# A change to a kernel

A Trainium2 kernel in Tile. Each change is traced through the code before it is run; then its result is given, and at the end why.

## The inputs

From the reference program:

~~~python
D_MODEL = 1024
BATCH = 1
SEQ = 1024
DEPTH = 1
DEC_BATCH = 1
DEC_SEQ = 32
PAST_LEN = 1024
CHUNK = 64
D_ATT = D_MODEL // 2
D_SSM = D_MODEL // 2
D_MIX = D_ATT + D_SSM
N_HEADS = D_ATT // 64
HEAD_DIM = 64
SSM_GROUP = 16
N_SSM_GROUPS = D_SSM // SSM_GROUP
STATE_DIM = 64
Q_BLOCK = 128
EPS = 1e-6
D_IN = 4 * D_ATT + 2 * D_SSM
kernel_name = 'hymba_s5_stickbreaking_stream_step'
~~~

The reference program's inputs, by name, type and shape:

~~~text
x_prompt: float32 [1, 1024, 1024]
x_sample: float32 [1, 32, 1024]
cache_k: float32 [1, 1, 1024, 8, 64]
cache_v: float32 [1, 1, 1024, 8, 64]
state_ssm_re: float32 [1, 1, 32, 64]
state_ssm_im: float32 [1, 1, 32, 64]
ln_g: float32 [1, 1024]
w_in: float32 [1, 1024, 3072]
ssm_a_re: float32 [1, 32, 64]
ssm_a_im: float32 [1, 32, 64]
ssm_log_dt: float32 [1, 32]
ssm_b_re: float32 [1, 32, 64, 16]
ssm_b_im: float32 [1, 32, 64, 16]
ssm_c_re: float32 [1, 32, 16, 64]
ssm_c_im: float32 [1, 32, 16, 64]
ssm_d: float32 [1, 512]
w_glu: float32 [1, 512, 512]
b_glu: float32 [1, 512]
g_att: float32 [1, 512]
g_ssm: float32 [1, 512]
w_out: float32 [1, 1024, 1024]
final_g: float32 [1024]
~~~

## The kernel

This version passes the check below. Parts that the changes do not touch are left out, as marked.

~~~python
import math
from contextlib import ExitStack
import concourse.bass as bass
import concourse.tile as tile
from concourse import mybir
from concourse._compat import with_exitstack
F32 = mybir.dt.float32
F32R = mybir.dt.float32r
BF = mybir.dt.bfloat16
I32 = mybir.dt.int32
AF = mybir.ActivationFunctionType
OP = mybir.AluOpType
D = 1024
TP = 1024
TS = 32
T = TP + TS
H = 8
KT = D // 128
EPS = 1e-6
TC = [(0, 256), (256, 384), (640, 416)]
# ... lines 21 to 26 stand in the diff
CW = 1057
RATIO = (0.55, 1.1, 1.1, 1.1, 1.1, 1.1, 1.1, 0.7)
VIRT = 1500.0
@with_exitstack
def hymba_step(ctx, tc, xT, xn, w_in, ln_g, kcT, vc, w_glu, b_glu, w_out, g_att, g_ssm, final_g,
               prm, h0, bmat, cvec, cbd, dsk, consts_in,
               y_out, kT_out, vT_out, st_out):
    nc = tc.nc
    const = ctx.enter_context(tc.tile_pool(name="const", bufs=1))
    big = ctx.enter_context(tc.tile_pool(name="big", bufs=1))
    wst = ctx.enter_context(tc.tile_pool(name="wst", bufs=2))
    dram = ctx.enter_context(tc.tile_pool(name="dram", bufs=1, space=bass.MemoryType.DRAM))
    psum = ctx.enter_context(tc.tile_pool(name="psum", bufs=1, space=bass.MemoryType.PSUM))
    ctx.enter_context(tc.manual_schedule())
    def pt(tag, n):
        return psum.tile([128, 512], F32, name=tag, tag=tag, bufs=n)
    def p_pj():
        return pt("pj", 2)
# ... lines 45 to 48 left out
    def p_pv():
        return pt("pv", 1)
    def act(out, in_, f=AF.Copy, **kw):
        nc.scalar.activation(out, in_, f, **kw)
    def tt(out, a, b, op, eng=None):
        (eng or nc.vector).tensor_tensor(out, a, b, op)
    def ts(out, a, s1, s2, o1, o2=None, eng=None):
        if o2 is None:
            (eng or nc.vector).tensor_scalar(out, a, s1, None, o1)
        else:
            (eng or nc.vector).tensor_scalar(out, a, s1, s2, o1, o2)
    lng = const.tile([128, KT], F32, name="lng")
    nc.sync.dma_start(lng, ln_g)
    xh = big.tile([128, KT, T], F32R, name="xh")
    xl = big.tile([128, KT, T], F32R, name="xl")
    raw_t, hi_t, lo_t = {}, {}, {}
    NWC = 24
    def w_load(ci):
        r = wst.tile([128, KT // 2, 128], F32, name="w_raw", bufs=1)
        nc.scalar.dma_start(r, w_in[ci // 2][:, KT // 2 * (ci % 2):KT // 2 * (ci % 2 + 1)])
        raw_t[ci] = r
    def w_split(ci, eng=None):
        if ci % 2 == 0:
            hi_t[ci // 2] = wst.tile([128, KT, 128], F32R, name="w_hi")
            lo_t[ci // 2] = wst.tile([128, KT, 128], F32R, name="w_lo")
        c = slice(KT // 2 * (ci % 2), KT // 2 * (ci % 2 + 1))
        h, l = hi_t[ci // 2][:, c], lo_t[ci // 2][:, c]
        act(h, raw_t[ci])
        tt(l, raw_t.pop(ci), h, OP.subtract, eng or nc.gpsimd)
    U0, GS0, Q0 = 0, 4, 8
# ... lines 79 to 85 left out
    mhalf = const.tile([128, 1], F32, name="mhalf")
    nc.vector.memset(mhalf, -0.5)
    gatt = const.tile([128, 4], F32, name="gatt")
    gssm = const.tile([128, 4], F32, name="gssm")
    bglu = const.tile([128, 4], F32, name="bglu")
    rsA = const.tile([128, 9], F32, name="rsA")
    rsS = const.tile([128, 9], F32, name="rsS")
    Q = {}
    def open_pair0():
        p0 = ctx.enter_context(tc.tile_pool(name="p0", bufs=1))
# ... lines 96 to 107 left out
        Q["sqA"] = p0.tile([128, T], F32, name="sqA")
    qB, kB, kL, vS = {}, {}, {}, {}
    kvst = ctx.enter_context(tc.tile_pool(name="kvst", bufs=2))
# ... lines 111 to 122 stand in the diff
        a_ = const.tile([128, 9], F32, name="sums1")
        b_ = const.tile([128, 9], F32, name="sums2")
        nc.vector.memset(s_, 1.0)
        for b in range(9):
            n = min(128, T - 128 * b)
            nc.tensor.matmul(pp[:n, b:b + 1], sq[:, 128 * b:128 * b + n], ones,
                             start=True, stop=True)
        nc.vector.tensor_copy(s_[:, 0:8], pp[:, 0:8])
        nc.vector.tensor_copy(s_[0:TS, 8:9], pp[0:TS, 8:9])
        rsqrt(rs, s_, 1.0 / 512, a_, b_)
    s2 = ExitStack()
    ss = s2.enter_context(tc.tile_pool(name="ss", bufs=1))
    pin = ss.tile([128, 3, 16], F32, name="pin")
    nc.sync.dma_start(pin, prm)
    xTr = xT.rearrange("(k p) t -> p k t", p=128)
    rsx = const.tile([128, T], F32, name="rsx")
    xin = tc.tile_pool(name="xin", bufs=1, side="right")
    xp = xin.__enter__()
    xr = {}
    def x_load(i):
        t0, n = TC[i]
        xr[i] = xp.tile([128, KT, n], F32, name=f"xr{i}")
        for k in range(0, KT, 4):
            nc.sync.dma_start(xr[i][:, k:k + 4], xTr[:, k:k + 4, t0:t0 + n])
    def x_split(i, k):
        t0, n = TC[i]
        c = xh[:, k, t0:t0 + n]
        act(c, xr[i][:, k], scale=lng[:, k:k + 1])
        nc.vector.scalar_tensor_tensor(xl[:, k, t0:t0 + n], xr[i][:, k], lng[:, k:k + 1], c,
# ... lines 152 to 168 stand in the diff
            nc.tensor.matmul(ps[:m, b:b + 1], sq[:, 0, 128 * b:128 * b + m], ones, start=True, stop=True)
            if m < 128:
                nc.vector.tensor_copy(rst[:m, 1, b0 + b:b0 + b + 1], ps[:m, b:b + 1])
                nb_ = b
            else:
                nb_ = b + 1
# ... lines 175 to 187 stand in the diff
        t0, n = TC[0]
        if h == 0:
            xr[0] = xp.tile([128, KT, n], F32, name="xr0")
        nc.scalar.dma_start(xr[0][:, c], xTr[:, c, t0:t0 + n])
# ... lines 192 to 194 left out
    nc.sync.dma_start(ident, consts_in[:, 0:128])
    cst = xp.tile([128, 160], F32, name="cst")
    nc.sync.dma_start(cst, consts_in[:, 128:288])
    nc.sync.dma_start(gatt, g_att)
    nc.sync.dma_start(gssm, g_ssm)
    nc.sync.dma_start(bglu, b_glu)
    nc.vector.memset(rst[:, 1], 1.0)
    for h in range(2):
        raw_t[h] = w0[:, 4 * h:4 * h + 4]
    for h in range(2):
        w_split(h, nc.vector)
        for k in range(4 * h, 4 * h + 4):
# ... lines 207 to 214 stand in the diff
            f[0] -= 1
        while later and later[0][0] <= 0:
            later.pop(0)[1]()
    def proj(ci, evac, bank=p_pj):
        wh, wl = hi_t.pop(ci), lo_t.pop(ci)
        for i, (t0, n) in enumerate(TC):
            ps = bank()
            for k in range(KT):
                for a, b, f in ((wh, xh, 0), (wh, xl, 1), (wl, xh, 2)):
                    nc.tensor.matmul(ps[:, :n], a[:, k], b[:, k, t0:t0 + n],
                                     start=(k == 0 and f == 0), stop=(k == KT - 1 and f == 2))
                if i < 2 and k == 4 and ci + 1 < NWC:
                    w_split(2 * ci + 2 + i)
                if k == 1 and i and 2 * ci + 2 + i < 2 * NWC:
                    w_load(2 * ci + 2 + i)
                yield 3 * (n + 6) / 2.4
                run_later()
            evac(i, t0, n, ps)
        yield 0.0
# ... lines 234 to 237 left out
    def flush():
        while later:
            run_later()
    def split_q(p, st):
        def evac(i, t0, n, ps):
            m = min(n, TP - t0)
            c = slice(t0, t0 + m)
# ... lines 245 to 248 left out
            tt(qa[64:128, c], qo[0:64, :m], qa[0:64, c], OP.subtract)
            tt(qb[0:64, c], qo[64:128, :m], qb[64:128, c], OP.subtract)
            if m < n:
                for hh in range(2):
                    r = slice(64 * hh, 64 * hh + 64)
                    s = 32 * (2 * (p % 2) + hh)
                    act(Q["BDh"][r, p, s:s + 32], qo[r, m:n])
                    tt(Q["BDl"][r, p, s:s + 32], qo[r, m:n], Q["BDh"][r, p, s:s + 32], OP.subtract)
        return evac
    def split_k(p, st):
        def evac(i, t0, n, ps):
            m = min(n, TP - t0)
            c = slice(t0, t0 + m)
            ko = scaled(i, t0, n, ps, st)
            nc.sync.dma_start(kT_out[p * 128:(p + 1) * 128, t0:t0 + n], ko[:, :n])
            ka, kb, kl = Q["K"], kB[p % 2], kL[p % 2]
# ... lines 265 to 274 left out
    def split_v(p, st):
        def evac(i, t0, n, ps):
            vo = scaled(i, t0, n, ps, st)
            nc.sync.dma_start(vT_out[p * 128:(p + 1) * 128, t0:t0 + n], vo[:, :n])
            def fin():
# ... lines 280 to 290 left out
            later.append([5, fin])
        return evac
    def stack_v(dst, src):
        for hh in range(2):
            act(dst[:, :, 192 * hh:192 * hh + 64], src[:, :, 64 * hh:64 * hh + 64])
        for hh in range(2):
            tt(dst[:, :, 64 + 64 * hh:128 + 64 * hh], src[:, :, 64 * hh:64 * hh + 64],
               dst[:, :, 192 * hh:192 * hh + 64], OP.subtract)
    def drain(g):
        for _ in g:
            pass
    def wout_gen():
        for k in range(KT):
            for c in (slice(0, 512), slice(512, 1024)):
                r = wst.tile([128, 512], F32, name="w_raw", bufs=1)
                nc.scalar.dma_start(r, w_out[:, k, c])
                yield 900.0
                act(xh[:, k, c], r)
                tt(xl[:, k, c], r, xh[:, k, c], OP.subtract, nc.gpsimd)
                yield 900.0
    with ExitStack() as s1:
        Y1 = {}
        def open_y1():
            nc.vector.tensor_copy(identb, ident)
            nc.vector.tensor_copy(maskb, cst)
            xin.__exit__(None, None, None)
            y1 = s1.enter_context(tc.tile_pool(name="y1", bufs=1, side="right"))
            Y1["y"] = y1.tile([128, 4, T], F32, name="y_nat")
            Y1["sq"] = y1.tile([128, T], F32, name="sqS")
# ... lines 320 to 331 stand in the diff
            n_p[0] += 1
            return P[:, n_p[0] - 1]
        gp = nc.gpsimd
        def stt(out, a, sc, b_, o1, o2):
            nc.vector.scalar_tensor_tensor(out, a, sc, b_, o1, o2)
        def exp_(out, x, t1, t2):
            ts(t1, x, 1.4426950408889634, MAGIC, OP.mult, OP.add, gp)
            ts(t1, t1, MAGIC, -126.0, OP.subtract, OP.max, gp)
            ts(t1, t1, 127.0, None, OP.min, None, gp)
            ts(t2, t1, -0.693359375, None, OP.mult, None, gp)
            tt(t2, t2, x, OP.add, gp)
            ts(out, t1, 2.12194440e-4, None, OP.mult, None, gp)
            tt(t2, t2, out, OP.add, gp)
            ts(out, t2, 1.0 / 5040, 1.0 / 720, OP.mult, OP.add, gp)
            for i in range(5, -1, -1):
                tt(out, out, t2, OP.mult, gp)
                ts(out, out, 1.0 / math.factorial(i), None, OP.add, None, gp)
            ts(t1, t1, 127.0, 8388608.0, OP.add, OP.mult, gp)
            ki = ss.tile([128, 16], I32, name="ki")
            gp.tensor_copy(ki, t1)
            tt(out, out, ki.bitcast(F32), OP.mult, gp)
        hpi = ss.tile([128, 1], F32, name="hpi")
        nc.vector.memset(hpi, math.pi / 2)
        def sincos(s_out, c_out, u, t1):
# ... lines 356 to 368 stand in the diff
        m8, ph, pl, p8 = pv(), pv(), pv(), pv()
        PWn = ss.tile([128, 16, 9], F32, name="PWn")
        are, aim, ldt = pin[:, 0], pin[:, 1], pin[:, 2]
        dt, mag, ang, fr, fi, w1, w2, w3, phi, den, x1, x2, sn, cs_, ar1 = [pv() for _ in range(15)]
        def params_a():
            exp_(dt, ldt, w1, w2)
            tt(ang, aim, dt, OP.mult, gp)
            ts(w1, ang, 1.0 / (2 * math.pi), MAGIC, OP.mult, OP.add, gp)
            ts(w1, w1, MAGIC, None, OP.subtract, None, gp)
            c1 = 6.28125
            c2 = 0.0019350051879882812
            c3 = 2 * math.pi - c1 - c2
            for c in (c1, c2, c3):
                ts(w2, w1, -c, None, OP.mult, None, gp)
                tt(ang, ang, w2, OP.add, gp)
            ts(phi, ang, 1.0 / (2 * math.pi), 0.5, OP.mult, OP.min, gp)
            ts(phi, phi, -0.5, None, OP.max, None, gp)
            tt(w3, are, dt, OP.mult, gp)
            exp_(mag, w3, w1, w2)
            tt(m8, mag, mag, OP.mult, gp)
            tt(m8, m8, m8, OP.mult, gp)
            tt(m8, m8, m8, OP.mult, gp)
            ts(p8, phi, 8.0, None, OP.mult, None, gp)
            ts(w1, p8, MAGIC, MAGIC, OP.add, OP.subtract, gp)
            tt(p8, p8, w1, OP.subtract, gp)
            ts(ph, p8, MAGIC / 4096, MAGIC / 4096, OP.add, OP.subtract, gp)
# ... lines 395 to 400 stand in the diff
            tt(den, x1, x2, OP.add)
            nc.vector.reciprocal(den, den)
            sincos(sn, cs_, phi, x1)
# ... lines 404 to 410 stand in the diff
                cm(PW[:, 0, :, s + 1:2 * s + 1], PW[:, 1, :, s + 1:2 * s + 1],
# ... lines 412 to 417 stand in the diff
            tt(x2, ai1, aim, OP.mult)
            tt(sn, ai1, are, OP.mult)
            tt(cs_, ar1, aim, OP.mult)
            tt(x1, x1, x2, OP.add)
# ... lines 422 to 477 stand in the diff
                for a in range(4):
# ... lines 479 to 484 stand in the diff
                nc.tensor.matmul(o, W[:, 0, a].rearrange("p j c -> p (j c)"), cb[:, 0, a],
                                 start=True, stop=False)
                nc.tensor.matmul(o, W[:, 1, a].rearrange("p j c -> p (j c)"), cb[:, 1, a],
# ... lines 488 to 493 stand in the diff
               dst[rr, 8 * m:8 * m + 8][:, None, :].to_broadcast([32, 16, 8]), OP.mult)
# ... lines 495 to 506 stand in the diff
            def evac(i, t0, n, ps):
                mm = min(n, TP - t0)
                for a, e, c in ((0, mm, t0 // 8), (mm, n, 129)):
                    if e > a:
                        tt(uj[:, :, c:c + (e - a) // 8], ps[:, a:e].rearrange("p (n j) -> p j n", j=8),
                           rsx[:, t0 + a:t0 + e].rearrange("p (n j) -> p j n", j=8), OP.mult)
                if i == 2:
# ... lines 514 to 528 stand in the diff
                for r in range(2):
                    for g2 in range(2):
                        nc.tensor.matmul(pb[g2 * 64:g2 * 64 + 64, r * NCH:(r + 1) * NCH],
# ... lines 532 to 571 stand in the diff
                for a in (a0, a0 + 1):
                    for g2 in range(2):
                        g = 2 * a + g2
                        o = py[g2][:, (a - a0) * NCH:(a - a0 + 1) * NCH]
                        r = slice(64 * g2, 64 * g2 + 64)
                        nc.tensor.matmul(o, Tg[:, :, g], U[:, g], start=True, stop=False)
                        for ri in range(2):
                            nc.tensor.matmul(o, V[r, ri, a].rearrange("p i c -> p (i c)"),
                                             S[r, ri, a, 0:NCH], start=False, stop=(ri == 1))
# ... lines 581 to 592 stand in the diff
                tg = Y1["g"][:, m, t0:t0 + n]
                act(tg, zo[:, :n], AF.Sigmoid)
                tt(tg, tg, zo[:, :n], OP.mult)
            return evac
        ev = {}
        def at_step(slot, k, f, *a):
# ... lines 599 to 632 stand in the diff
            gl = s1.enter_context(tc.tile_pool(name="gl", bufs=1, side="right"))
            G["p"] = gl
            G["h"] = gl.tile([128, 4, 512], F32R, name="wgh")
            G["l"] = gl.tile([128, 4, 512], F32R, name="wgl")
            for k in range(4):
                wgr = gl.tile([128, 512], F32, name="wgr")
# ... lines 639 to 644 stand in the diff
        YH = {}
        def glu_y(i):
            t0, n = TC[i]
            gl = G["p"]
            yh = gl.tile([128, 4, NM], F32R, name="yh")
            yl = gl.tile([128, 4, NM], F32R, name="yl")
            act(yh[:, :, :n], Y1["y"][:, :, t0:t0 + n])
# ... lines 652 to 657 stand in the diff
                ps = p_z()
                for k in range(4):
                    for f, (a, b) in enumerate(((G["h"], yh), (G["h"], yl), (G["l"], yh))):
                        nc.tensor.matmul(ps[:, :n], a[:, k, m * 128:(m + 1) * 128], b[:, k, :n],
                                         start=(k == 0 and f == 0), stop=(k == 3 and f == 2))
                sg = G["p"].tile([128, NM], F32, name="sg", bufs=2)
                act(sg[:, :n], ps[:, :n], AF.Sigmoid, bias=bglu[:, m:m + 1])
                yv = Y1["y"][:, m, t0:t0 + n]
                tt(yv, yv, sg[:, :n], OP.mult)
                sq = Y1["sq"][:, t0:t0 + n]
                if m == 0:
                    act(sq, yv, AF.Square)
# ... lines 670 to 697 stand in the diff
    qB[1] = at.tile([128, TP], F32R, name="qB1")
    kB[1] = at.tile([128, TP], F32R, name="kB1")
    kL[1] = at.tile([128, TP], F32R, name="kL1")
    vS[1] = at.tile([128, 8, 256], F32R, name="vS1")
    NC_ = 2
    cbuf = [at.tile([128, CW], F32, name=f"cb{i}") for i in range(NC_)]
# ... lines 704 to 707 left out
    flags = set()
# ... lines 709 to 713 left out
    def z_tile(mms, width, dst, mask):
# ... lines 715 to 717 left out
        if mask is not None:
            nc.tensor.matmul(ps[:, width - mask.shape[1]:width], identb, mask, start=False, stop=True)
        act(dst[0], ps[:, :width], AF.Sigmoid, scale=-SC)
        act(dst[1], ps[:, :width], AF.Sigmoid, scale=SC)
    def beta(n):
        if n <= 512:
            return at.tile([128, 512], F32, name="betaS", bufs=2)
        return at.tile([128, CW - 1], F32, name="betaL", bufs=4)
# ... lines 726 to 728 left out
    def s1_unit(p, h, j, out):
        q = Q["A"] if h == 0 else qB[p % 2]
        k = Q["K"] if h == 0 else kB[p % 2]
        r = slice(64 * h, 64 * h + 64)
        nm = 256 * (j + 1)
        fin = None
        for t in (2 * j, 2 * j + 1):
            n = 128 * (t + 1)
            c, be = c_tile(), beta(n if t % 2 else n + 128)
            out.append(be)
            o = CW - 1 - n
            qs = slice(128 * t, 128 * t + 128)
            for s0 in range(0, nm, 512):
# ... lines 742 to 746 left out
                if fin is not None:
                    s1_fin(*fin)
                    fin = None
                yield 2 * (e - s0 + 6) / 2.4 + 55
            fin = c, be, n
# ... lines 752 to 894 left out
    def pipeline():
# ... lines 896 to 907 left out
        for i, u in enumerate(units + [None, None]):
            out = []
            if u is None:
                first = iter(())
                n1 = 0
            elif u[0] == "dec":
                first = decode_s1(u[1], out)
                n1 = 10
            else:
# ... lines 917 to 922 left out
                n1 = 2 * (1 + j // 2)
# ... lines 924 to 986 left out
    def weave(main, fill):
# ... lines 988 to 1003 left out
        for c in main:
# ... lines 1005 to 1010 left out
            while have > 0 and not wait[1]:
# ... lines 1012 to 1015 left out
        while not wait[1]:
            assert step() is not None or wait[1]
# ... lines 1018 to 1039 left out
    with ExitStack() as s4:
        ou = s4.enter_context(tc.tile_pool(name="ou", bufs=2))
# ... lines 1042 to 1045 left out
        O, X, S = {}, {}, {}
# ... lines 1047 to 1055 left out
        def split(b):
            n, _ = blk(b)
            S[b] = ou.tile([128, 8, 128], F32R, name="oh"), ou.tile([128, 8, 128], F32R, name="ol")
# ... lines 1059 to 1065 left out
        for b in range(9):
# ... lines 1067 to 1072 left out
            for hf in range(2):
                cs = slice(512 * hf, 512 * hf + 512)
                for br, rs in ((1, rsS), (0, rsA)):
                    ps = p_z() if br else p_pj()
                    for k in range(4):
                        kk = 4 * br + k
# ... lines 1079 to 1081 left out
                    nc.vector.scalar_tensor_tensor(y[:n, cs], ps[:n], rs[:n, b:b + 1],
                                                   (xx if br else y)[:n, cs], OP.mult, OP.add)
# ... lines 1084 to 1086 left out
            sq = ou.tile([128, D], F32, name="sqy")
            nc.scalar.activation(sq[:n], y[:n], AF.Square, accum_out=s2_[:n, 0:1])
# ... lines 1089 to 1091 left out
def _layout(i):
    import numpy as np
    f = np.float32
    A = {k: np.asarray(v) for k, v in i.items()}
    x = np.concatenate([A["x_prompt"][0], A["x_sample"][0]], 0)
    perm = np.concatenate([m * 128 + np.arange(128).reshape(8, 16).T.reshape(-1) for m in range(4)])
# ... lines 1098 to 1104 left out
    w_in = np.stack([a.reshape(8, 128, 128).transpose(1, 0, 2) for a in order])
    w_glu = A["w_glu"][0][perm][:, perm].reshape(4, 128, 512).transpose(1, 0, 2)
    wo = A["w_out"][0]
    w_out = np.concatenate([wo[:512], wo[512:][perm]], 0).reshape(8, 128, 1024).transpose(1, 0, 2)
    col = lambda a: a.reshape(-1, 128).T
    pair = lambda a: a.reshape(16, 2, 64).transpose(1, 2, 0).reshape(128, 16)
    prm = np.stack([pair(A["ssm_a_re"][0]), pair(A["ssm_a_im"][0]),
                    pair(np.repeat(A["ssm_log_dt"][0][:, None], 64, 1))], 1)
    h0 = np.stack([pair(A["state_ssm_re"][0, 0]), pair(A["state_ssm_im"][0, 0])], 1)
    pairc = lambda a: a.reshape(16, 2, 64, 16).transpose(1, 2, 0, 3).reshape(128, 16, 16)
    bmat = np.stack([pairc(A["ssm_b_re"][0]), pairc(A["ssm_b_im"][0])], 1)
    ct = [A[n][0].transpose(0, 2, 1) for n in ("ssm_c_re", "ssm_c_im")]
    cvec = np.stack([pairc(a) for a in ct], 1)
    cbd = np.zeros((128, 2, 16, 2, 16), f)
    for g2 in range(2):
# ... lines 1120 to 1131 stand in the diff
        "w_glu": w_glu, "b_glu": col(A["b_glu"][0][perm]), "w_out": w_out,
        "g_att": col(A["g_att"][0]), "g_ssm": col(A["g_ssm"][0][perm]), "final_g": A["final_g"],
        "prm": prm, "h0": h0, "bmat": bmat, "cvec": cvec, "cbd": cbd.reshape(128, 2, 16, 32),
        "dsk": dsk, "consts_in": cst,
    }
_OUTS = [("y_out", (T, D)), ("kT_out", (512, T)), ("vT_out", (512, T)), ("st_out", (128, 4, 16))]
def kernel(**inputs):
    import numpy as np
    import concourse.bacc as bacc
    from concourse.bass_utils import run_bass_kernel_spmd
    nc = bacc.Bacc("TRN2", target_bir_lowering=False, num_devices=1)
    arrays, args = {}, []
    for name, a in _layout(inputs).items():
        a = np.ascontiguousarray(a)
        arrays[f"in_{name}"] = a
        args.append(nc.dram_tensor(f"in_{name}", a.shape, mybir.dt.from_np(a.dtype), kind="ExternalInput").ap())
    for name, shape in _OUTS:
        args.append(nc.dram_tensor(name, shape, F32, kind="ExternalOutput").ap())
# ... lines 1150 to 1152 left out
    y, kT, vT, st = (np.asarray(r[n]) for n, _ in _OUTS)
    heads = lambda a, n: a.T.reshape(1, 1, n, 8, 64)
# ... lines 1155 to 1158 left out
    return tuple(np.ascontiguousarray(a) for a in out)
~~~

## The check

Each version is built for the chip and then run in the instruction-level simulator with its race detector on. The run must end, and the outputs must be finite and agree with the reference within bounds. A version can fail by a data race, a semaphore race, a deadlock, NaN or inf, wrong values, a read of memory that it has not written, or a refusal by the build. The simulator fills memory that was never written with NaN and refuses most reads of bytes that still belong to an earlier tile. Tile gives a tile its slot at its first write; tiles of one tag take their slots in the order in which the code first writes them, while other ready work may be reordered; a deadlock over slots is found when the kernel is built.

## Change 1, to the kernel above

~~~diff
--- before.py
+++ after.py
@@ -21,6 +21,12 @@
 NM = 416
 NCH = 133
 NB = 134
+NK = 25
+RSW = (2, 2, 2)
+RSS = (9, 12, 16)
+PST = 18
+TMB = 1
+WAIT = {"W": 2, "U": 8, "b": 2, "S": 2, "glu": 4}
 MAGIC = 12582912.0
 TURN = 6.2831845
 NEG = -1e30
@@ -111,12 +117,13 @@
     ssm_d = [dram.tile([128, T], F32, name=f"ssm_d{m}") for m in range(4)]
     att_d = [dram.tile([128, T], F32, name=f"att_d{m}") for m in range(4)]
     def rsqrt(out, src, inv_n, t1, t2):
-        stt = nc.vector.scalar_tensor_tensor
-        ts(t1, src, inv_n, EPS, OP.mult, OP.add)
-        tt(out, t1, mhalf[:t1.shape[0]].to_broadcast(list(t1.shape)), OP.pow, nc.gpsimd)
-        stt(t2, t1, -0.5, out, OP.mult, OP.mult)
-        tt(t2, t2, out, OP.mult)
-        stt(out, t2, 1.5, out, OP.add, OP.mult)
+        g = nc.gpsimd
+        ts(t1, src, inv_n, EPS, OP.mult, OP.add, g)
+        tt(out, t1, mhalf[:t1.shape[0]].to_broadcast(list(t1.shape)), OP.pow, g)
+        tt(t2, out, out, OP.mult, g)
+        tt(t2, t2, t1, OP.mult, g)
+        ts(t2, t2, -0.5, 1.5, OP.mult, OP.add, g)
+        tt(out, out, t2, OP.mult, g)
     def sums(rs, sq):
         pp = p_tr()
         s_ = const.tile([128, 9], F32, name="sums")
@@ -152,17 +159,19 @@
                                        OP.mult, OP.subtract)
     def x_sq(i):
         act(xr[i], xr[i], AF.Square)
-    def x_add(i):
-        sq = xr[i]
-        for h in (4, 2, 1):
-            tt(sq[:, 0:h], sq[:, 0:h], sq[:, h:2 * h], OP.add)
     rsc = const.tile([128, 9], F32, name="rsc")
     rst = const.tile([128, 2, 9], F32, name="rst")
     def x_rs(i):
         t0, n = TC[i]
         sq = xr[i]
+        x_sq(i)
+        yield 1
+        for h in (4, 2, 1):
+            tt(sq[:, 0:h], sq[:, 0:h], sq[:, h:2 * h], OP.add)
+            yield 1
         nb = (n + 127) // 128
         b0 = t0 // 128
+        yield RSW[i]
         ps = p_tr()
         for b in range(nb):
             m = min(128, n - 128 * b)
@@ -175,13 +184,15 @@
         nc.vector.tensor_copy(rst[:, 1, b0:b0 + nb_], ps[:, :nb_])
         c = slice(b0, b0 + nb)
         rsqrt(rsc[:, c], rst[:, 1, c], 1.0 / D, rst[:, 0, c], rst[:, 1, c])
+        yield 6
         pb = p_tr()
         for b in range(nb):
             m = min(128, n - 128 * b)
             nc.tensor.matmul(pb[:, 128 * b:128 * b + m], rsc[:m, b0 + b:b0 + b + 1].to_broadcast([m, 128]),
                              ident[:m, :m], start=True, stop=True)
         act(rsx[:, t0:t0 + n], pb[:, :n])
-    w0 = xp.tile([128, KT, 128], F32, name="w0")
+        done.add(f"rs{i}")
+    w0 = ss.tile([128, KT, 128], F32, name="w0", tag="U", bufs=2)
     for h in range(2):
         c = slice(4 * h, 4 * h + 4)
         nc.sync.dma_start(w0[:, c], w_in[0][:, c])
@@ -207,8 +218,29 @@
             x_split(0, k)
     for k in range(KT):
         x_split(1, k)
-    x_sq(0)
-    x_add(0)
+    tasks, done = [], set()
+    now = [0]
+    def spawn(g):
+        tasks.append([0, g])
+    def tick():
+        now[0] += 1
+        for t in list(tasks):
+            w = t[0]
+            if (w not in done) if isinstance(w, str) else (w > now[0]):
+                continue
+            try:
+                w = next(t[1])
+            except StopIteration:
+                tasks.remove(t)
+                continue
+            t[0] = w if isinstance(w, str) else now[0] + w
+    def p_c():
+        n_b[0] += 1
+        return p_pv() if n_b[0] % 3 == 2 else p_pj()
+    def after(f, m):
+        if m >= 0:
+            yield f"{f}{m}"
+    n_b = [0]
     later = []
     def run_later():
         for f in list(later):
@@ -320,12 +352,12 @@
             Y1["g"] = y1.tile([128, 4, T], F32, name="tgs")
         h0t = ss.tile([128, 2, 16], F32, name="h0t")
         nc.sync.dma_start(h0t, h0)
-        bm = ss.tile([128, 2, 16, 16], F32, name="bm", tag="E")
+        bm = ss.tile([128, 2, 16, 16], F32, name="bm", tag="Y")
         nc.sync.dma_start(bm, bmat)
         dst = ss.tile([128, 32], F32, name="dst")
         nc.sync.dma_start(dst, dsk)
-        kidx = ss.tile([128, NB], F32, name="kidx")
-        nc.sync.dma_start(kidx, consts_in[:, 288:288 + NB])
+        kidx = ss.tile([128, NK], F32, name="kidx")
+        nc.sync.dma_start(kidx, consts_in[:, 288:288 + NK])
         P = ss.tile([128, 24, 16], F32, name="P")
         n_p = [0]
         def pv():
@@ -356,13 +388,17 @@
             act(s_out, u, AF.Sin, scale=TURN)
             stt(t1, u, -1.0, u, OP.mult, OP.min)
             act(c_out, t1, AF.Sin, scale=TURN, bias=hpi)
-        def cm(ore, oim, ar, ai, br, bi, t, eng=None):
-            tt(ore, ar, br, OP.mult, eng)
-            tt(t, ai, bi, OP.mult, eng)
-            tt(ore, ore, t, OP.subtract, eng)
-            tt(oim, ar, bi, OP.mult, eng)
-            tt(t, ai, br, OP.mult, eng)
-            tt(oim, oim, t, OP.add, eng)
+        def cms(ore, oim, ar, ai, br, bi, t, eng=None, conj=False):
+            for o, a, b, c, d, f in ((ore, ar, br, ai, bi, conj), (oim, ar, bi, ai, br, not conj)):
+                tt(o, a, b, OP.mult, eng)
+                yield
+                tt(t, c, d, OP.mult, eng)
+                yield
+                tt(o, o, t, OP.add if f else OP.subtract, eng)
+                yield
+        def cm(*a):
+            for _ in cms(*a):
+                pass
         PW = ss.tile([128, 2, 16, 9], F32, name="PW")
         bb = ss.tile([128, 2, 16, 16], F32, name="bb")
         fin = ss.tile([128, 4, 16], F32, name="fin")
@@ -395,6 +431,7 @@
             tt(pl, p8, ph, OP.subtract, gp)
             gp.memset(PW[:, 0, :, 0:1], 1.0)
             gp.memset(PW[:, 1, :, 0:1], 0.0)
+            done.add("pa")
         def params_b():
             tt(x1, are, are, OP.mult)
             tt(x2, aim, aim, OP.mult)
@@ -404,7 +441,7 @@
             tt(PW[:, 0, :, 1], mag, cs_, OP.mult)
             tt(PW[:, 1, :, 1], mag, sn, OP.mult)
         def params_c():
-            t9 = ss.tile([128, 16, 8], F32, name="t9")
+            t9 = ss.tile([128, 16, 8], F32, name="t9", tag="Ms")
             for s in (1, 2, 4):
                 br = PW[:, 0, :, s:s + 1].to_broadcast([128, 16, s])
                 bi = PW[:, 1, :, s:s + 1].to_broadcast([128, 16, s])
@@ -412,6 +449,7 @@
                    PW[:, 0, :, 1:s + 1], PW[:, 1, :, 1:s + 1], br, bi, t9[:, :, :s], gp)
             ts(PWn, PW[:, 1], -1.0, None, OP.mult, None, gp)
         def params_d():
+            yield "pb"
             ai1 = PW[:, 1, :, 1]
             ts(ar1, PW[:, 0, :, 1], -1.0, None, OP.add)
             tt(x1, ar1, are, OP.mult)
@@ -422,56 +460,95 @@
             tt(x2, sn, cs_, OP.subtract)
             tt(fr, x1, den, OP.mult)
             tt(fi, x2, den, OP.mult)
-            tb = ss.tile([128, 16, 16], F32, name="tb", tag="rot_t")
+            tb = ss.tile([128, 16, 16], F32, name="tb", tag="tW")
             frb = fr[:, :, None].to_broadcast([128, 16, 16])
             fib = fi[:, :, None].to_broadcast([128, 16, 16])
-            cm(bb[:, 0], bb[:, 1], bm[:, 0], bm[:, 1], frb, fib, tb)
-        M = {}
-        def s_rot(m):
+            for _ in cms(bb[:, 0], bb[:, 1], bm[:, 0], bm[:, 1], frb, fib, tb):
+                yield 1
+            done.add("pd")
+        M = {m: {} for m in range(4)}
+        RT = ss.tile([128, 2, 16, NK], F32, name="RT")
+        def angles():
+            u = ss.tile([128, 16, NK], F32, name="ang_u", tag="bst")
+            v = ss.tile([128, 16, NK], F32, name="ang_v", tag="W")
+            sb = [128, 16, NK]
+            kb = kidx[:, None, :].to_broadcast(sb)
+            yield "pa"
+            tt(v, kb, p8[:, :, None].to_broadcast(sb), OP.mult)
+            yield 1
+            ts(v, v, MAGIC, MAGIC, OP.add, OP.subtract)
+            yield 1
+            tt(u, kb, ph[:, :, None].to_broadcast(sb), OP.mult)
+            yield 1
+            tt(u, u, v, OP.subtract)
+            yield 1
+            tt(v, kb, pl[:, :, None].to_broadcast(sb), OP.mult)
+            yield 1
+            tt(u, u, v, OP.add)
+            yield 1
+            ts(u, u, 0.5, -0.5, OP.min, OP.max)
+            yield 1
+            sincos(RT[:, 1], RT[:, 0], u, v)
+            params_b()
+            done.add("pb")
+            yield 2
+            params_c()
+            done.add("pc")
+        def s_tables(m):
+            z = M[m]
             g = slice(4 * m, 4 * m + 4)
-            rot = ss.tile([128, 2, 4, NB], F32, name="rot", bufs=2)
-            u = ss.tile([128, 4, NB], F32, name="rot_v")
-            v = ss.tile([128, 4, NB], F32, name="rot_t")
-            sb = [128, 4, NB]
-            kb = kidx[:, None, :].to_broadcast(sb)
-            tt(v, kb, p8[:, g][:, :, None].to_broadcast(sb), OP.mult)
-            ts(v, v, MAGIC, MAGIC, OP.add, OP.subtract)
-            tt(u, kb, ph[:, g][:, :, None].to_broadcast(sb), OP.mult)
-            tt(u, u, v, OP.subtract)
-            tt(v, kb, pl[:, g][:, :, None].to_broadcast(sb), OP.mult)
-            tt(u, u, v, OP.add)
-            ts(u, u, 0.5, -0.5, OP.min, OP.max)
-            sincos(rot[:, 1], rot[:, 0], u, v)
-            M[m] = {"rot": rot}
-        def s_tables(m):
-            e = nc.gpsimd
-            g = slice(4 * m, 4 * m + 4)
+            yield from after("V", m - 1)
+            yield from after("T", m - 1)
             cb = ss.tile([128, 2, 4, 32], F32, name="cb")
             nc.sync.dma_start(cb, cbd[:, :, g])
-            ts(cb[:, 1], cb[:, 1], -1.0, None, OP.mult)
             cv = ss.tile([128, 2, 4, 16], F32, name="cv")
             nc.sync.dma_start(cv, cvec[:, :, g])
-            ts(cv[:, 1], cv[:, 1], -1.0, None, OP.mult)
-            W = ss.tile([128, 2, 4, 8, 16], F32, name="W")
-            V = ss.tile([128, 2, 4, 8, 16], F32, name="V", bufs=2)
-            t = ss.tile([128, 4, 8, 16], F32, name="tW", tag="rot_t")
+            yield "pb"
+            yield from after("S", m - 1)
+            rot = z["rot"] = ss.tile([128, 2, 4, NB], F32, name="rot", bufs=2)
             tv = ss.tile([128, 4, 8, 16], F32, name="tV")
             sh = [128, 4, 8, 16]
+            far = [RT[:, r, g, 16:24][:, :, :, None].to_broadcast(sh) for r in range(2)]
+            near = [RT[:, r, g, 0:16][:, :, None, :].to_broadcast(sh) for r in range(2)]
+            ro = [rot[:, r, :, 0:128].rearrange("p q (a b) -> p q a b", b=16) for r in range(2)]
+            cm(ro[0], ro[1], far[0], far[1], near[0], near[1], tv, gp)
+            gp.tensor_copy(rot[:, :, :, 128], RT[:, :, g, 24])
+            gp.tensor_copy(rot[:, :, :, 129:NB], RT[:, :, g, 0:5])
+            dec = z["dec"] = ss.tile([128, 4, NB], F32, name="dec")
+            gp.tensor_copy(dec, m8[:, g][:, :, None].to_broadcast([128, 4, NB]))
+            gp.memset(dec[:, :, 0:1], 0.0)
+            gp.memset(dec[:, :, 129:130], 0.0)
+            done.add(f"rot{m}")
+            ts(cb[:, 1], cb[:, 1], -1.0, None, OP.mult, None, gp)
+            ts(cv[:, 1], cv[:, 1], -1.0, None, OP.mult, None, gp)
+            yield "pd"
+            yield from after("T", m - 1)
+            W = ss.tile([128, 2, 4, 8, 16], F32, name="W")
+            t = ss.tile([128, 4, 8, 16], F32, name="tW")
             pr = PW[:, 0, g, 0:8][:, :, ::-1][:, :, :, None].to_broadcast(sh)
             pi = PW[:, 1, g, 0:8][:, :, ::-1][:, :, :, None].to_broadcast(sh)
             xr_ = bb[:, 0, g][:, :, None, :].to_broadcast(sh)
             xi_ = bb[:, 1, g][:, :, None, :].to_broadcast(sh)
-            cm(W[:, 0], W[:, 1], pr, pi, xr_, xi_, t)
+            for _ in cms(W[:, 0], W[:, 1], pr, pi, xr_, xi_, t):
+                yield 1
+            z.update(cb=cb, W=W)
+            done.add(f"W{m}")
+            yield from after("Y", m - 2)
+            V = z["V"] = ss.tile([128, 2, 4, 8, 16], F32, name="V", bufs=2)
             pr = PW[:, 0, g, 1:9][:, :, ::-1][:, :, :, None].to_broadcast(sh)
             pi = PWn[:, g, 1:9][:, :, ::-1][:, :, :, None].to_broadcast(sh)
             xr_ = cv[:, 0][:, :, None, :].to_broadcast(sh)
             xi_ = cv[:, 1][:, :, None, :].to_broadcast(sh)
-            cm(V[:, 0], V[:, 1], pr, pi, xr_, xi_, tv, e)
-            M[m].update(cb=cb, W=W, V=V)
+            for _ in cms(V[:, 0], V[:, 1], pr, pi, xr_, xi_, tv, gp):
+                yield 1
+            done.add(f"V{m}")
         def s_mats(m):
             z = M[m]
-            W = z["W"]
-            cb = z["cb"]
+            yield f"W{m}"
+            yield WAIT["W"]
+            yield from after("S", m - 1)
+            yield from after("Y", m - TMB)
+            W, cb = z["W"], z["cb"]
             WT = ss.tile([128, 2, 4, 128], F32, name="WT")
             for r in range(2):
                 pp = p_tr()
@@ -479,6 +556,7 @@
                     nc.tensor.transpose(pp[:, a * 128:(a + 1) * 128],
                                         W[:, r, a].rearrange("p j c -> p (j c)"), ident)
                 act(WT[:, r], pp.rearrange("p (a b) -> p a b", a=4))
+                yield 1
             pm = p_tr()
             for a in range(4):
                 o = pm[:, a * 32:(a + 1) * 32]
@@ -488,6 +566,7 @@
                                  start=False, stop=True)
             Ms = ss.tile([128, 16, 8], F32, name="Ms")
             act(Ms, pm[:, :128].rearrange("p (g c) -> p c g", c=16))
+            yield 1
             dd = ss.tile([128, 16, 8], F32, name="dd")
             rr = slice(96, 128)
             tt(dd[rr], ident[rr, 112:128][:, :, None].to_broadcast([32, 16, 8]),
@@ -495,12 +574,13 @@
             tt(Ms[rr], Ms[rr], dd[rr], OP.add)
             md = dram.tile([128, 128], F32, name="md", bufs=2)
             nc.sync.dma_start(md, Ms.rearrange("p c g -> p (c g)"))
-            Tm = ss.tile([128, 8, 128], F32, name="Tm")
+            Tm = ss.tile([128, 8, 128], F32, name="Tm", bufs=TMB)
             nc.gpsimd.memset(Tm, 0.0)
             mdr = md.rearrange("(d c) n -> c d n", c=16)
             for j in range(8):
                 nc.sync.dma_start(Tm[16 * j:16 * j + 16, 0:8 - j], mdr[:, j:8])
             z.update(WT=WT, Tm=Tm)
+            done.add(f"T{m}")
         def u_evac(m):
             uj = ss.tile([128, 8, NCH], F32, name="uj", bufs=2)
             nc.gpsimd.memset(uj[:, :, 128:129], 0.0)
@@ -514,15 +594,24 @@
                     ud = dram.tile([8, 128, NCH], F32, name="ud", bufs=4)
                     nc.sync.dma_start(ud.rearrange("j p n -> p j n"), uj)
                     UD[m] = ud
+                    done.add(f"u{m}")
             return evac
         UD = {}
         def u_load(m):
+            yield f"u{m}"
+            yield from after("Y", m - 2)
+            yield 2
             U = ss.tile([128, 8, NCH], F32, name="U", bufs=2)
             nc.sync.dma_start(U, UD[m].rearrange("j (c g) n -> (j c) g n", g=8))
             M[m]["U"] = U
+            done.add(f"U{m}")
         def s_states(m):
             z = M[m]
-            U, WT, rot = z["U"], z["WT"], z["rot"]
+            yield f"T{m}"
+            yield f"U{m}"
+            yield from after("Y", m - 1)
+            yield WAIT["U"]
+            U, WT, rot, dec = z["U"], z["WT"], z["rot"], z["dec"]
             b = ss.tile([128, 2, 4, NB], F32, name="bst")
             for a in range(4):
                 pb = p_z()
@@ -532,40 +621,37 @@
                                          WT[:, r, a, g2 * 64:g2 * 64 + 64], U[:, 2 * a + g2],
                                          start=True, stop=True)
                 act(b[:, :, a, 1:NB], pb[:, :2 * NCH].rearrange("p (r n) -> p r n", r=2))
-            g = slice(4 * m, 4 * m + 4)
-            dec = ss.tile([128, 4, NB], F32, name="dec")
-            nc.vector.tensor_copy(dec, m8[:, g][:, :, None].to_broadcast([128, 4, NB]))
-            nc.vector.memset(dec[:, :, 0:1], 0.0)
-            nc.vector.memset(dec[:, :, 129:130], 0.0)
+                yield 1
             E = ss.tile([128, 2, 4, NB], F32, name="E")
-            t = ss.tile([128, 4, NB], F32, name="rot_t")
+            t = ss.tile([128, 4, NB], F32, name="st_t")
             n1 = slice(1, NB)
-            c, s = rot[:, 0, :, n1], rot[:, 1, :, n1]
-            br, bi = b[:, 0, :, n1], b[:, 1, :, n1]
-            tt(E[:, 0, :, n1], br, c, OP.mult)
-            tt(t[:, :, n1], bi, s, OP.mult)
-            tt(E[:, 0, :, n1], E[:, 0, :, n1], t[:, :, n1], OP.add)
-            tt(E[:, 1, :, n1], bi, c, OP.mult)
-            tt(t[:, :, n1], br, s, OP.mult)
-            tt(E[:, 1, :, n1], E[:, 1, :, n1], t[:, :, n1], OP.subtract)
-            nc.vector.memset(E[:, :, :, 0:1], 0.0)
-            for r in range(2):
-                nc.vector.tensor_copy(E[:, r, :, 129], h0t[:, r, 4 * m:4 * m + 4])
+            gp.memset(E[:, :, :, 0:1], 0.0)
+            yield WAIT["b"]
+            for _ in cms(E[:, 0, :, n1], E[:, 1, :, n1], rot[:, 0, :, n1], rot[:, 1, :, n1],
+                         b[:, 0, :, n1], b[:, 1, :, n1], t[:, :, n1], None, True):
+                yield 1
+            nc.vector.tensor_copy(E[:, :, :, 129], h0t[:, :, 4 * m:4 * m + 4])
             for r in range(2):
                 nc.vector.tensor_tensor_scan(E[:, r].rearrange("p a n -> p (a n)"),
                                              dec.rearrange("p a n -> p (a n)"),
                                              E[:, r].rearrange("p a n -> p (a n)"), 0.0,
                                              OP.mult, OP.add)
-            cm(b[:, 0], b[:, 1], E[:, 0], E[:, 1], rot[:, 0], rot[:, 1], t)
-            for r in range(2):
-                nc.vector.tensor_copy(fin[:, r, 4 * m:4 * m + 4], b[:, r, :, 128])
-                nc.vector.tensor_copy(fin[:, 2 + r, 4 * m:4 * m + 4], b[:, r, :, 133])
+                yield 1
+            for _ in cms(b[:, 0], b[:, 1], E[:, 0], E[:, 1], rot[:, 0], rot[:, 1], t):
+                yield 1
+            f4 = fin.rearrange("p (s r) g -> p s r g", r=2)
+            for i_, n in ((0, 128), (1, 133)):
+                gp.tensor_copy(f4[:, i_, :, 4 * m:4 * m + 4], b[:, :, :, n])
             z["S"] = b
+            done.add(f"S{m}")
         def s_out(m):
             z = M[m]
+            yield f"S{m}"
+            yield f"V{m}"
+            yield WAIT["S"]
             U, Tm, V, S = z["U"], z["Tm"], z["V"], z["S"]
             Tg = Tm.rearrange("p i (c g) -> p (i c) g", g=8)
-            Y = ss.tile([128, 8, NCH], F32, name="Y", tag="E")
+            Y = ss.tile([128, 8, NCH], F32, name="Y")
             Yv = Y.rearrange("p (a h) n -> p h a n", h=2)
             for a0 in (0, 2):
                 py = [p_z(), p_z()]
@@ -581,12 +667,14 @@
                 for g2 in range(2):
                     act(Yv[:, g2, a0:a0 + 2], py[g2][:, :2 * NCH].rearrange("p (g n) -> p g n", g=2),
                         AF.Gelu_apprx_tanh)
+                yield 1
             yd = dram.tile([128, 8, NCH], F32, name="yd", bufs=2)
             nc.sync.dma_start(yd, Y)
-            yj = ss.tile([128, 8, NCH], F32, name="uj", bufs=2)
+            yj = ss.tile([128, 8, NCH], F32, name="yj", tag="uj", bufs=2)
             nc.sync.dma_start(yj, yd.rearrange("(i c) g n -> (c g) i n", c=16))
             nc.gpsimd.tensor_copy(Y1["y"][:, m, 0:TP].rearrange("p (n i) -> p i n", i=8), yj[:, ::-1, 0:128])
             nc.gpsimd.tensor_copy(Y1["y"][:, m, TP:T].rearrange("p (n i) -> p i n", i=8), yj[:, ::-1, 129:133])
+            done.add(f"Y{m}")
         def gs_evac(m):
             def evac(i, t0, n, ps):
                 zo = scaled(i, t0, n, ps, kvst)
@@ -599,34 +687,28 @@
             ev.setdefault((slot, k), []).append((f, a))
         def slot(i, g):
             for k, _ in enumerate(g):
+                tick()
                 for f, a in ev.pop((i, k), []):
                     f(*a)
             assert not [e for e in ev if e[0] == i], ev
         for k in range(KT):
             at_step(0, k + 1, x_split, 2, k)
-        at_step(0, 8, x_sq, 1)
-        at_step(0, 8, x_add, 1)
-        at_step(0, 9, params_b)
-        at_step(0, 9, params_c)
-        at_step(0, 10, x_rs, 0)
-        at_step(0, 12, x_sq, 2)
-        at_step(0, 12, x_add, 2)
-        at_step(0, 20, x_rs, 1)
-        at_step(0, 21, params_d)
-        at_step(1, 2, x_rs, 2)
+        for i in range(3):
+            at_step(0, RSS[i], spawn, x_rs(i))
+        at_step(0, PST, spawn, angles())
+        at_step(0, PST, spawn, params_d())
         params_a()
         at_step(1, 8, open_y1)
-        at_step(1, 8, s_rot, 0)
-        at_step(1, 10, s_tables, 0)
+        at_step(0, 23, spawn, s_tables(0))
         for m in range(4):
-            at_step(m + 2, 0, u_load, m)
-            at_step(m + 2, 2, s_mats, m)
-            at_step(m + 2, 8, s_states, m)
+            at_step(m + 1, 0, spawn, u_load(m))
+            at_step(m + 1, 0, spawn, s_mats(m))
+            at_step(m + 1, 1, spawn, s_states(m))
             if m < 3:
-                at_step(m + 2, 12, s_rot, m + 1)
-                at_step(m + 2, 14, s_tables, m + 1)
-            at_step(m + 3, 6, s_out, m)
+                at_step(m + 2, 0, spawn, s_tables(m + 1))
+            at_step(m + 2, 0, spawn, s_out(m))
         def open_glu():
+            yield "Y3"
             nc.sync.dma_start(st_out, fin)
             s2.close()
             open_pair0()
@@ -639,6 +721,8 @@
                 nc.sync.dma_start(wgr, w_glu[:, k])
                 act(G["h"][:, k], wgr)
                 tt(G["l"][:, k], wgr, G["h"][:, k], OP.subtract)
+                yield 1
+            done.add("G")
         def lag(f):
             return lambda *a: later.append([6, lambda: f(*a)])
         G = {}
@@ -652,6 +736,9 @@
             tt(yl[:, :, :n], Y1["y"][:, :, t0:t0 + n], yh[:, :, :n], OP.subtract)
             YH[i] = yh, yl
         def glu(i):
+            yield "G" if i == 0 else f"glu{i - 1}"
+            glu_y(i)
+            yield WAIT["glu"]
             t0, n = TC[i]
             yh, yl = YH[i]
             for m in range(4):
@@ -670,28 +757,35 @@
                 else:
                     act(sg[:, :n], yv, AF.Square)
                     tt(sq, sq, sg[:, :n], OP.add, nc.gpsimd)
-        def ssm_gate(m):
-            yv = Y1["y"][:, m]
-            nc.vector.scalar_tensor_tensor(yv, yv, gssm[:, m:m + 1], Y1["g"][:, m], OP.mult, OP.mult)
-            nc.sync.dma_start(ssm_d[m], yv)
-        at_step(6, 18, open_glu)
-        at_step(7, 4, glu_y, 0)
-        at_step(7, 16, glu, 0)
-        at_step(7, 18, glu_y, 1)
-        at_step(8, 10, glu, 1)
-        at_step(8, 12, glu_y, 2)
-        at_step(9, 4, glu, 2)
-        at_step(9, 20, lambda: sums(rsS, Y1["sq"]))
-        for m in range(4):
-            at_step(10, 4 + 4 * m, ssm_gate, m)
+                yield 2
+            done.add(f"glu{i}")
+        def ssm_gate():
+            yield "glu2"
+            for m in range(4):
+                yv = Y1["y"][:, m]
+                nc.vector.scalar_tensor_tensor(yv, yv, gssm[:, m:m + 1], Y1["g"][:, m], OP.mult, OP.mult)
+                nc.sync.dma_start(ssm_d[m], yv)
+                yield 2
+            sums(rsS, Y1["sq"])
+        at_step(6, 0, spawn, open_glu())
+        for i in range(3):
+            at_step(6, 0, spawn, glu(i))
+        at_step(6, 0, spawn, ssm_gate())
+        def until(f):
+            while f not in done:
+                assert tasks
+                tick()
         slot(0, proj(U0, lag(u_evac(0)), p_z))
         for m in range(1, 4):
-            slot(m, proj(U0 + m, u_evac(m)))
+            slot(m, proj(U0 + m, u_evac(m), p_c))
         for m in range(4):
-            slot(4 + m, proj(GS0 + m, gs_evac(m)))
+            slot(4 + m, proj(GS0 + m, gs_evac(m), p_c))
+        until("G")
         slot(8, proj(Q0, split_q(0, kvst)))
         slot(9, proj(Q0 + 1, split_k(0, kvst)))
         slot(10, proj(Q0 + 2, split_v(0, kvst)))
+        while tasks:
+            tick()
         flush()
     s3 = ctx.enter_context(ExitStack())
     at = s3.enter_context(tc.tile_pool(name="at", bufs=1))
@@ -1120,12 +1214,12 @@
         cbd[64 * g2:64 * g2 + 64, :, :, g2] = cvec[64 * g2:64 * g2 + 64]
     dsk = np.zeros((128, 32), f)
     dsk[112:128] = A["ssm_d"][0].reshape(32, 16).T
-    cst = np.zeros((128, 288 + NB), f)
+    cst = np.zeros((128, 288 + NK), f)
     cst[:, 0:128] = np.eye(128)
     r = np.arange(128)
     cst[:, 128:256] = np.where(r[None, :] >= r[:, None], NEG, 0.0)
     cst[:, 256:288] = np.where(r[None, :32] >= (r % 32)[:, None], NEG, 0.0)
-    cst[:, 288:] = np.concatenate([np.arange(129), np.arange(5)])
+    cst[:, 288:] = np.concatenate([np.arange(16), 16 * np.arange(9)])
     return {
         "xT": x.T, "xn": x, "w_in": w_in, "ln_g": col(A["ln_g"][0]),
         "kcT": A["cache_k"][0, 0].reshape(1024, 512).T, "vc": A["cache_v"][0, 0].reshape(1024, 512),
~~~

### Trace

1. The hunks, in diff order.
 - Constants: `NK`, `RSW`, `RSS`, `PST`, `TMB`, `WAIT`.
 - `rsqrt` moves wholly to GpSimd.
 - `x_add` folds into `x_rs`, now a generator. `w0` moves from `xp` to `ss` tag "U".
 - The scheduler is added: `spawn`, `tick`, `done`, `after`, `p_c`.
 - `bm` takes tag "Y"; `kidx` shrinks to 25 columns.
 - `cms` is the generator form of `cm`. `t9` takes tag "Ms", `tb` tag "tW".
 - `RT` and `angles` replace `s_rot`; `ang_u` is on "bst", `ang_v` on "W".
 - `s_tables`, `s_mats`, `u_load`, `s_states`, `s_out` and the glu parts become tasks with flags.
 - The step table and driver are rewritten; `cst` gets the 25 indices.

2. `rsqrt`. t1 = src/n + eps, out = t1^-0.5, t2 = out·out·t1, then 1.5 - 0.5·t2, then out·t2: the same Newton step. In `x_rs`, t2 and src are both `rst[:, 1, c]`, but src is consumed by the first line. Are any operands in PSUM, which the Trainium skill's PSUM page forbids to GpSimd? `x_rs` passes `rst`, `sums` passes `s_`, both SBUF. The final caller is left out. These two callers close.

3. `NK` and the angles. `cst[:, 288:]` holds 16 + 9 = 25 values: 0..15, then 0, 16, ..., 128. `far` is columns 16..23, `near` is 0..15, so rotation index 16a+b covers 0..127. Column 128 comes from `RT[..., 24]`, index 128. Columns 129..133 come from `RT[..., 0:5]`, indices 0..4. This equals the old `np.arange(129), np.arange(5)`. Closed.

4. `cms`. With conj false it gives ar·br - ai·bi and ar·bi + ai·br. With conj true, as in `s_states`, a is the rotation and b the state: c·br + s·bi and c·bi - s·br. That matches the removed lines.

5. Shared tags. "U" has two slots: `w0`, U0, then U1 in the slot of `w0`, whose reads are before slot 0. U2 needs U0's slot, and `after("Y", 0)` puts it after the last read in `s_out(0)`. "Y": `bm` is last read before `pd`, and `s_out(0)` is behind `V0`, which is behind `pd`. "W": `ang_v` is last read by `sincos` before `pb`; W waits for `pd`. "tW": `tb` ends at `pd`. "Ms": `t9` is used two ticks after `pb`, while `W0` needs `pd`, at least six ticks after it. Closed by those flags.

6. `x_rs` and its time. Who writes `rsx` before its first read? The write is the last part: `act(rsx[:, t0:t0 + n], pb[:, :n])`. In `slot`, `tick()` comes before the actions of step k, and step 9 spawns `x_rs(0)`, since `RSS[0]` is 9. By hand:
 - k=10: `x_sq(0)`, `yield 1`.
 - k=11, 12, 13: the adds for h = 4, 2, 1, each with `yield 1`.
 - k=14: `nb` and `b0`, then `yield RSW[i]` = 2.
 - k=16: matmuls, copies, `rsqrt`, then `yield 6`.
 - k=22: `pb` and the write of `rsx[:, 0:256]`.

7. The reader. Slot 0 is `slot(0, proj(U0, lag(u_evac(0)), p_z))`. `proj` runs k 0..7 for chunk 0; after the resume from yield 7, `run_later()` runs and then `evac(0, ...)`, which appends `[6, ...]`. The next `run_later` calls follow yields 8, 9, 10, 11, 12, 13, taking the count to 5, 4, 3, 2, 1, 0. So the real evacuation is emitted after step 13 and before step 14. It executes `tt(uj..., ps[:, a:e]..., rsx[:, t0 + a:t0 + e]..., OP.mult)` with t0 = 0, a = 0, e = 256. The write in step 6 is emitted at step 22, nine steps later.

8. Can anything delay that reader? `later` starts empty and has this single entry, so no entry blocks the head of the list. `lag` has no flag test. `done.add(f"rs{i}")` is set, but no printed line waits for "rs0". Does another write fill `rsx` first? It is made by `const.tile([128, T], F32, name="rsx")`, and the only printed write is in `x_rs`; the `memset` is on `rst[:, 1]`. Check of the count against the removed table: old `x_rs(0)` ran whole at step 10, before 13; old `x_rs(1)` at 20, before its evacuation after yield 21; old `x_rs(2)` at (1, 2), before (1, 5). All three fit, so the count stands.

9. Chunk 1: spawn at 12, square at 13, adds at 14, 15, 16, then 17, `rsqrt` at 19, write at tick 25, which is (1, 0). Its evacuation runs after yield 21: the same fault again. Chunk 2: spawn at 16, square 17, adds 18, 19, 20, then 21, 23, write at 29, which is (1, 4). Its evacuation follows yield 5 of slot 1, so chunk 2 is in time.

10. Does the manual schedule or Tile mend the order? Tile tracks dependencies in traced order. A read traced before the write gets no edge from that write; the later write instead waits for the read. The read therefore meets bytes with no writer on every schedule.

11. Remaining places. `s_states` writes `E` column 0 by `gp.memset` and 129 by a copy after `cms`, before the scan; `dec` zeros at 0 and 129 are set in `s_tables`. `b` column 0 is first written by the final `cms`, which writes all of 0..133. `glu(i)` waits for "G" or the previous chunk, and `until("G")` guards the opening of slot 8. `ssm_gate` calls `sums` after its gating, with the squares complete at "glu2".

12. Space. `ss` gains Y 4256, RT 3200, tW 2048 and st_t 2144, and loses rot_v 2144, rot_t 2144, t9 512 and, with slots padded to 32 bytes, 416 of `kidx`: +6432 bytes beside `y1`. The lines that make some `const` and `kvst` tiles are left out, so the total cannot be formed, and no refusal can be claimed.

13. Weighing. The certain fault is met first: `u_evac(0)` multiplies by `rsx[:, 0:256]` at step 13, while its only write is emitted at step 22, and chunk 1 repeats it. The bytes were never written. NaN in `uj` would be the downstream sign, and a space refusal is only possible. The forecast is a read of unwritten memory.

Verdict before the run: it reads memory that it has not written, or goes out of bounds (chance of passing: 4 in 100).

### Result

The version read memory that it had not written, or went out of bounds.

~~~text
RuntimeError: Attempt to read data for sbuf tensor rsx_103 (id: 20) accessed memory that's uninitialized
~~~

## Trying a fix

Steps 6, 7 and 9 found it: the uninitialized bytes of `rsx_103` are `rsx` columns that `u_evac(0)` multiplies by before `x_rs` writes them. Each write trails its spawn by 13 ticks, so `RSS[0]` may be at most 0 and `RSS[1]` at most 8; 16 already serves chunk 2.

~~~diff
--- before.py
+++ after.py
@@ -24,5 +24,5 @@
 NK = 25
 RSW = (2, 2, 2)
-RSS = (9, 12, 16)
+RSS = (0, 8, 16)
 PST = 18
 TMB = 1
~~~

The writes now come at ticks 13, 21 and 29, and their readers follow steps 13, 21 and 30. The two inputs moved earlier are split before slot 0; `xr[2]` keeps its place after its last split at step 8. The simulator was reached, so the build accepted the space. The margins are zero but fixed by trace order. What remains is a hidden fault, such as the left-out caller of `rsqrt` giving `t1` and `t2` one tile. Chance of passing: 80 in 100.

The patched version passed the check.

The run confirms that every `rsx` write now precedes its reader; it was not run on a chip. The patch cures the fault and gives up only the later spawns of `x_rs(0)` and `x_rs(1)`. "The margins are zero" holds for chunks 0 and 1; chunk 2 writes at 29 and is read after 30. The message names no columns. No printed line enforces the order beyond these step counts: `lag` could be changed to wait on the `rs` flags, which no printed line uses. The `rsqrt` alias was a guess.

## Why change 1 failed

The deciding rule is that a read must be emitted after the write that it needs; Tile's tracking gives an earlier-traced read no edge from a later write. Before the change, `x_rs` ran whole at steps 10 and 20, ahead of both reads. By the code a chip would be harmed (not run): both chunks would be scaled by whatever the SBUF held, so `uj` would be wrong.

The trace in hindsight. The forecast was right. Steps 6 and 7 decided it, and chunk 0 is the likely reader in the message. Recounted, both hold, as do step 9's ticks 25 and 29 and step 12's sum of 11648 - 5216 = 6432 bytes. Step 8 speaks only of printed writes of `rsx`; the message agrees that some of the bytes read had none before the read. Steps 2 and 12 left doubts on left-out lines, the last `rsqrt` caller and the space total. The result shows that the build accepted the failing version, and the patched version's pass settles both for the check.

To carry over. When a block that ran at one step becomes a generator spread over ticks, recount the tick of each write against every consumer that is placed by a fixed step or countdown, and check whether any consumer waits on the flag that the generator sets.
